# A change to a kernel

A Trainium2 kernel in raw Bass. Each change is traced through the code before it is run; then its result is given, and at the end why.

## The inputs

From the reference program:

~~~python
D_MODEL = 1024
BATCH = 1
SEQ = 256
DEPTH = 2
DEC_BATCH = 8
DEC_SEQ = 8
PAST_LEN = 1024
PAGE_SIZE = 128
N_EVEN = (DEPTH + 1) // 2
N_ODD = DEPTH // 2
HEAD_DIM = 64
BLK = 128
RMS_EPS = 1e-6
NEG = -1e30
A_Q_HEADS = D_MODEL // 128
A_KV_HEADS = A_Q_HEADS // 4
A_GQA = A_Q_HEADS // A_KV_HEADS
A_WINDOW = 128
A_Q_W = A_Q_HEADS * HEAD_DIM
A_KV_W = A_KV_HEADS * HEAD_DIM
B_WIDTH = D_MODEL // 2
B_GROUP_CH = 16
B_GROUPS = B_WIDTH // B_GROUP_CH
B_STATE = 64
C_WIDTH = D_MODEL // 2
C_BLOCKS = 8
C_BLOCK_W = C_WIDTH // C_BLOCKS
C_CONV = 4
C_POWER = 8.0
D_PAIRS = ((128, 1), (512, 4), (2048, 16))
D_N_GROUPS = 3
D_HEADS_PER = 4
D_QKV_W = D_N_GROUPS * D_HEADS_PER * HEAD_DIM
D_OUT_W = D_HEADS_PER * HEAD_DIM
T5_BUCKETS = 32
T5_MAX_DIST = 2048
T5_HEADS = A_Q_HEADS + D_N_GROUPS * D_HEADS_PER
MOE_GROUPS = 4
MOE_PER_GROUP = 4
MOE_EXPERTS = MOE_GROUPS * MOE_PER_GROUP
MOE_TOPK = 2
MOE_FF = 256
EVEN_IN = A_Q_W + 2 * A_KV_W + B_WIDTH
EVEN_OUT = A_Q_W + B_WIDTH
~~~

The reference program's inputs, by name, type and shape:

~~~text
x_prompt: float32 [1, 256, 1024]
x_sample: float32 [8, 8, 1024]
cache_a_kv: float32 [1, 8, 128, 2, 2, 64]
state_b: float32 [1, 8, 32, 64, 2]
state_c_h: float32 [1, 8, 512]
state_c_conv: float32 [1, 8, 3, 512]
cache_d_g0: float32 [1, 8, 128, 2, 4, 64]
cache_d_g1: float32 [1, 8, 512, 2, 4, 64]
cache_d_g2: float32 [1, 8, 1024, 2, 4, 64]
rel_table: float32 [32, 20]
norm_mix: float32 [2, 1024]
norm_ffn: float32 [2, 1024]
norm_final: float32 [1024]
w_in_even: float32 [1, 1024, 1280]
w_out_even: float32 [1, 1024, 1024]
sinks_a: float32 [1, 8]
s5_a_re: float32 [1, 32, 64]
s5_a_im: float32 [1, 32, 64]
s5_log_dt: float32 [1, 32]
s5_b_re: float32 [1, 32, 64, 16]
s5_b_im: float32 [1, 32, 64, 16]
s5_c_re: float32 [1, 32, 16, 64]
s5_c_im: float32 [1, 32, 16, 64]
s5_d: float32 [1, 512]
s5_glu_w: float32 [1, 512, 512]
s5_glu_b: float32 [1, 512]
w_in_odd: float32 [1, 1024, 3328]
w_out_odd: float32 [1, 768, 1024]
conv_w: float32 [1, 4, 512]
conv_b: float32 [1, 512]
gate_a_w: float32 [1, 8, 64, 64]
gate_a_b: float32 [1, 512]
gate_x_w: float32 [1, 8, 64, 64]
gate_x_b: float32 [1, 512]
lru_lambda: float32 [1, 512]
moe_router_g: float32 [2, 1024, 4]
moe_router_g_b: float32 [2, 4]
moe_router_e: float32 [2, 1024, 16]
moe_router_e_b: float32 [2, 16]
moe_w_gate: float32 [2, 16, 1024, 256]
moe_w_up: float32 [2, 16, 1024, 256]
moe_w_down: float32 [2, 16, 256, 1024]
~~~

## The kernel

This version passes the check below. Parts that the changes do not touch are left out, as marked.

~~~python
import math
from contextlib import ExitStack
import numpy as np
import concourse.bass as bass
from concourse import mybir
F32 = mybir.dt.float32
I32 = mybir.dt.int32
U32 = mybir.dt.uint32
BF16 = mybir.dt.bfloat16
ALU = mybir.AluOpType
ACT = mybir.ActivationFunctionType
AX = mybir.AxisListType
# ... lines 13 to 15 left out
SEQ, NB, NS = 256, 8, 8
TOK = SEQ + NB * NS
ROWS = (P, P, NB * NS)
# ... lines 19 to 23 left out
NCH = TOK // CH
PCH = SEQ // CH
# ... lines 26 to 41 left out
def bias_of(table, heads, dist, far, dil):
    ok = (0 <= dist) & (dist <= far) & (dist % dil == 0)
    where = np.array([bucket(d) for d in range(int(max(dist.max(), 0)) + 1)])[np.maximum(dist, 0)]
    picked = np.moveaxis(table[where][..., heads], -1, 0)
    return np.where(ok, picked, np.float32(BIG))
# ... lines 47 to 61 left out
        self.eng, self.sem, self.n = eng, sem, 0
    def __call__(self, ins):
        self.n += 1
        ins.then_inc(self.sem, 1)
        self.eng.wait_ge(self.sem, self.n)
class Core:
    def __init__(self, nc, ctx):
        self.nc, self.ctx = nc, ctx
        sb = lambda name, shape, dt=F32: ctx.enter_context(nc.sbuf_tensor(name, shape, dt))
        self.ring = sb("ring", [P, RING * SLOT])
        self.resid = sb("resid", [P, 3, D])
        self.xnT = sb("xnT", [P, KC, TOK])
        self.ident = sb("ident", [P, P])
        self.small = sb("small", [P, 40 + 4 * KC])
        self.cols = self.small[:, 0:40]
        self.gains = self.small[:, 40:].rearrange("p (l k) -> p l k", l=4)
        self.stat = sb("stat", [P, 16])
        self.AR = 28900
        self.arena = sb("arena", [P, self.AR])
        self.bank = [ctx.enter_context(nc.psum_tensor(f"bank{i}", [P, 512], F32)) for i in range(8)]
        self.ring_in = [nc.alloc_semaphore(f"ring_in{i}") for i in range(SLOTS)]
        self.xg_in = [nc.alloc_semaphore(f"xg_in{i}") for i in range(3)]
        self.y_out = [nc.alloc_semaphore(f"y_out{i}") for i in range(2)]
        self.items, self.need, self.temp, self.cleared = None, None, [], []
    def set_items(self, items):
        self.items, self.need = items, []
        landed = [0] * SLOTS
        for at, _, _ in items:
            landed[at] += 16
            self.need.append(landed[at])
    def load_item(self, sp, i):
        at, n, src = self.items[i]
        sp.dma_start(self.slot(i, n), src).then_inc(self.ring_in[at], 16)
    def sem(self, name):
        self.temp.append(self.nc.alloc_semaphore(name))
        return self.temp[-1]
    def keep_sem(self, name):
        return self.nc.alloc_semaphore(name)
    def recycle(self):
        for sem in self.cleared:
            self.nc.release_semaphore(sem)
        nums = sorted(sem.num for sem in self.temp)
        while nums:
            n = 1
# ... lines 106 to 133 left out
def norm_steps(c, block, name, gain, xn):
# ... lines 135 to 138 left out
    def _(act):
        for t, rows in enumerate(ROWS):
# ... lines 141 to 145 left out
    def _(dve):
# ... lines 147 to 151 left out
        for t, rows in enumerate(ROWS):
            v.tensor_scalar(xn[0:rows, t], c.resid[0:rows, t], c.stat[0:rows, 6 + t:7 + t], None,
                            ALU.mult).then_inc(xn_ok, 1)
        for t, rows in enumerate(ROWS):
# ... lines 156 to 162 left out
    def _(pe):
        for t, rows in enumerate(ROWS):
# ... lines 165 to 182 left out
def even_arena(c):
    t = {}
    ar = Carve(c.arena, c.AR)
    t["qT"], t["qS"], t["kT"], t["v"] = ar.take(4, SEQ), ar.take(NB, 32), ar.take(TOK), ar.take(3, P)
    t["uT"] = ar.take(4, TOK)
    late = ar.take(640)
    t["late"], t["fin_p"] = late[:, 0:LATE_COLS], late[:, LATE_COLS:LATE_COLS + 2 * PAIRS].rearrange("p (r j) -> p r j", r=2)
    t["oaT"] = ar.take(4, TOK)
    t["obT"] = ar.take(4, TOK)
# ... lines 192 to 232 left out
def even_mixer_block(c, x, ev, copies, zeroed):
# ... lines 234 to 258 left out
    braw, ct = (ev["in"][:, 3 * PAIRS + 512 * q:3 * PAIRS + 512 * (q + 1)].rearrange("p (r j c) -> p r j c", r=2, c=GC)
                for q in range(2))
    late = ev["late"]
    bs = late[:, 0:2 * SK].rearrange("p (v k) -> p v k", v=2)
    sinks, sinks_s = late[:, 2 * SK:2 * SK + A_H], late[:, 2 * SK + A_H:2 * SK + A_H + 2]
    state0 = late[:, 2 * SK + A_H + 2:LATE_COLS].rearrange("p (r b j) -> p r b j", r=2, b=NB)
    sm = [ev["small"][:, q] for q in range(30)]
    (dt, x1, th, turns, ca, cb, ex, r8, sn, cs, lr, li, n1, den, t1s, t2s, cr, ci) = sm[0:18]
    pa, pb = sm[18:20]
    st = {k: ev["st"][:, n] for n, k in enumerate("0S1")}
    bank = lambda name: c.bank[BANK_JOBS.index(name) % 8]
    def claim(pe, name):
        n = BANK_JOBS.index(name)
        if n >= 8:
            emptied(pe, BANK_JOBS[n - 8])
    def filled(eng, name):
        eng.wait_ge(full, BANK_JOBS.index(name) + 1)
    def emptied(eng, name):
        if name in ACT_JOBS:
            eng.wait_ge(a_empty, ACT_JOBS.index(name) + 1)
# ... lines 279 to 285 stand in the diff
            for t, src in enumerate((x["x_prompt"][0, 0:P, :], x["x_prompt"][0, P:SEQ, :],
                                     x["x_sample"].rearrange("b s d -> (b s) d"))):
                sp.dma_start(c.resid[0:ROWS[t], t, :], src).then_inc(ld_x[t], 16)
            sp.dma_start(c.small[:, :], x["small"]).then_inc(ld_small, 16)
            c.load_item(sp, IT_U)
            c.load_item(sp, IT_QKV)
            sp.dma_start(late, x["even_late"]).then_inc(ld_late, 16)
            sp.dma_start(kcT, x["kc_a"]).then_inc(ld_kc, 16)
            sp.dma_start(vc, x["vc_a"]).then_inc(ld_kc, 16)
            sp.dma_start(bias, x["bias_a"]).then_inc(ld_bias, 16)
            c.load_item(sp, IT_GLU)
            sp.wait_ge(u_out, 64)
            for s in range(CH):
                sp.dma_start(U[GC * (CH - 1 - s):GC * (CH - s)],
                             bass.AP(tensor=x["u_rows"].tensor, offset=s * NCH,
                                     ap=[[TOK, GC], [GC * TOK, G], [1, NCH]])).then_inc(u_in, 16)
            sp.wait_ge(wuu0, 1)
            emptied(sp, "tau")
            grid = wuu.rearrange("p (j two) m -> p j two m", two=2)
# ... lines 305 to 383 left out
        def _(pe):
            def project(name, lhs):
                claim(pe, name)
                for k in range(KC):
                    last = nc.tensor.matmul(bank(name)[:, 0:TOK], lhs(k), c.xnT[:, k, :], start=(k == 0), stop=(k == KC - 1))
# ... lines 389 to 392 left out
            for t, rows in enumerate(ROWS):
# ... lines 394 to 447 left out
            for half in range(2):
                for b in range(4):
                    for kv in range(2):
# ... lines 451 to 453 left out
                        last = nc.tensor.matmul(out_s[:, P:SK], qS[rows, 4 * half + b, :],
                                                kT[rows, SEQ + 32 * half:SEQ + 32 * half + 32], start=True, stop=True)
# ... lines 456 to 466 left out
            for t, rows in enumerate(ROWS):
# ... lines 468 to 546 left out
            for i in range(4):
                claim(pe, f"g{i}")
                for k in range(4):
                    last = nc.tensor.matmul(bank(f"g{i}")[:, 0:TOK], glu[:, k, i * P:(i + 1) * P], ygT[:, k, :],
# ... lines 551 to 561 left out
        def _(act):
# ... lines 563 to 571 left out
            def square(t):
                act.wait_ge(ld_x[t], 16)
                nc.scalar.activation(xn[0:ROWS[t], t], c.resid[0:ROWS[t], t], ACT.Square,
                                     accum_out=c.stat[0:ROWS[t], t:t + 1]).then_inc(sq_ok, 1)
# ... lines 576 to 585 left out
            for i in range(4):
                filled(act, f"u{i}")
                nc.scalar.copy(uT[:, i, :].rearrange("p (s n) -> p n s", s=CH),
                               bank(f"u{i}")[:, 0:TOK].rearrange("p (n s) -> p n s", s=CH)).then_inc(a_empty, 1)
# ... lines 590 to 594 left out
            def queries(i):
                filled(act, f"q{i}")
                nc.scalar.copy(qS.rearrange("p b (i s) -> p b i s", i=4)[:, :, i, :],
                               bank(f"q{i}")[:, SEQ:TOK].rearrange("p (b s) -> p b s", b=NB))
                nc.scalar.copy(qT[:, i, :], bank(f"q{i}")[:, 0:SEQ]).then_inc(a_empty, 1)
# ... lines 600 to 607 left out
            nc.scalar.copy(kT, bank("k")[:, 0:TOK]).then_inc(a_empty, 1)
# ... lines 609 to 612 left out
            act.dma_start(x["o_a_kT"], kT[:, P:TOK]).then_inc(out, 16)
# ... lines 614 to 629 left out
            exps("S", 4, lambda n: SS[:, n // 2, n % 2, :])
# ... lines 631 to 646 left out
            for i in range(4):
                filled(act, f"g{i}")
                nc.scalar.activation(yT[:, i], bank(f"g{i}")[:, 0:TOK], ACT.Sigmoid,
# ... lines 650 to 653 left out
        def _(dve):
# ... lines 655 to 682 left out
            def scale(t):
                dve.wait_ge(rs_ok, t + 1)
                v.tensor_scalar(xn[0:ROWS[t], t], c.resid[0:ROWS[t], t], c.stat[0:ROWS[t], 6 + t:7 + t], None,
                                ALU.mult).then_inc(xn_ok, 1)
            def gain(t):
                rows = ROWS[t]
# ... lines 689 to 825 left out
            for i in range(4):
                filled(dve, f"z{i}")
                v.scalar_tensor_tensor(yT[:, i], uT[:, i], c.cols[:, COL_D + i:COL_D + i + 1], bank(f"z{i}")[:, 0:TOK],
# ... lines 829 to 833 left out
            for half in range(2):
                last = v.tensor_copy(oaT[:, :, SEQ + 32 * half:SEQ + 32 * half + 32].rearrange("p i (b s) -> p i b s", b=4),
                                     bank("oT")[:, half * P:(half + 1) * P].rearrange("p (b i s) -> p i b s", b=4, i=4))
            last.then_inc(d_empty, 1)
            for i in range(4):
                emptied(dve, f"g{i}")
                v.tensor_tensor(obT[:, i].rearrange("p (n s) -> p s n", s=CH), yT[:, i].rearrange("p (s n) -> p s n", s=CH),
                                ygT[:, i].rearrange("p (s n) -> p s n", s=CH), ALU.mult).then_inc(o_ok, 1)
    c.recycle()
def out_norm_steps(c, block, name, parts, items, gain, xn, wr):
    nc = c.nc
    done, added = c.sem(name + "_pe"), c.sem(name + "_added")
    sq_ok, ms_ok, rstd_ok = c.sem(name + "_sq"), c.sem(name + "_ms"), c.sem(name + "_rstd")
    xn_ok, pe_t, own, turned = c.sem(name + "_xn"), c.sem(name + "_pe_t"), c.sem(name + "_own"), c.sem(name + "_turned")
    lg_pe = c.sem(name + "_pe_logits")
    n_parts = len(parts)
    where = {}
    for item, k0, n in items:
        w = c.slot(item)[:, 0:n * D].rearrange("p (k n) -> p k n", k=n)
        for k in range(n):
            where[k0 + k] = w[:, k, :]
# ... lines 855 to 860 stand in the diff
                                            where[k][:, h * 512:(h + 1) * 512], start=(k == 0), stop=(k == n_parts - 1))
                last.then_inc(done, 1)
        def turn(t):
            rows = ROWS[t]
            pe.wait_ge(xn_ok, t + 1)
            for h in range(2):
                for k in range(4):
                    last = nc.tensor.transpose(c.bank[2 * t + h][:, k * rows:(k + 1) * rows],
                                               xn[0:rows, t, (4 * h + k) * P:(4 * h + k + 1) * P], c.ident[0:rows, 0:rows])
                last.then_inc(pe_t, 1)
        def logits(t):
            pe.wait_ge(turned, 2 * t + 2)
            for q in range(KC):
                last = nc.tensor.matmul(c.bank[6][0:ROWS[t], 32 * t:32 * t + 20], c.xnT[:, q, t * P:t * P + ROWS[t]],
                                        wr[0][:, q, :], start=(q == 0), stop=(q == KC - 1))
            last.then_inc(lg_pe, 1)
        for item, _, _ in items:
            c.arrived(pe, item)
        project(0)
        project(1)
        pe.wait_ge(wr[1], wr[2])
        turn(0)
        logits(0)
        project(2)
        turn(1)
        logits(1)
        turn(2)
        logits(2)
    @block.scalar
    def _(act):
        for t, rows in enumerate(ROWS):
            act.wait_ge(added, 2 * t + 2)
            nc.scalar.activation(xn[0:rows, t], c.resid[0:rows, t], ACT.Square,
                                 accum_out=c.stat[0:rows, t:t + 1]).then_inc(sq_ok, 1)
            act.wait_ge(ms_ok, t + 1)
            nc.scalar.activation(c.stat[:, 6 + t:7 + t], c.stat[:, 3 + t:4 + t], ACT.Sqrt).then_inc(rstd_ok, 1)
    @block.vector
    def _(dve):
        v, link = nc.vector, Link(dve, own)
        def add(t):
# ... lines 901 to 907 stand in the diff
            v.reciprocal(c.stat[:, 3 + t:4 + t], c.stat[:, 3 + t:4 + t]).then_inc(ms_ok, 1)
            dve.wait_ge(rstd_ok, t + 1)
            v.tensor_scalar(xn[0:ROWS[t], t], c.resid[0:ROWS[t], t], c.stat[0:ROWS[t], 6 + t:7 + t], None,
                            ALU.mult).then_inc(xn_ok, 1)
        def apply_gain(t):
            rows = ROWS[t]
            for h in range(2):
                dve.wait_ge(pe_t, 2 * t + h + 1)
                v.tensor_tensor(c.xnT[:, 4 * h:4 * h + 4, t * P:t * P + rows],
                                c.bank[2 * t + h][:, 0:4 * rows].rearrange("p (k r) -> p k r", k=4),
                                c.gains[:, gain, 4 * h:4 * h + 4].unsqueeze(2).broadcast_to([P, 4, rows]), ALU.mult)\
                    .then_inc(turned, 1)
        add(0)
        normalise(0)
        add(1)
        apply_gain(0)
        normalise(1)
        add(2)
        apply_gain(1)
        normalise(2)
        apply_gain(2)
    return xn_ok, lg_pe, done
PAIR_ROWS = 2 * TOK
# ... lines 931 to 940 left out
def moe_arena(c):
# ... lines 942 to 949 left out
    t |= {"xgT": ar.take(2, KC, P), "sg": ar.take(2, FF), "hid": ar.take(2, FF), "hidT": ar.take(2, 2, P),
          "xg": ar.take(3, D), "yo": ar.take(2, D), "lg": ar.take(3, 20), "R_room": ar.take(3 * E_N * 2), "idx": ar.take(2, PAIR_N),
# ... lines 952 to 962 left out
def route_steps(c, block, x, layer, m, ld, xn_ok, lg_pe, done):
    nc = c.nc
    n = f"r{layer}_"
    rows_out = c.sem(n + "rows_out")
    own, earg, eok = c.sem(n + "own"), c.sem(n + "exp_arg"), c.sem(n + "exp")
    sel_ok, pos_pe, S_ok, idx_pe = c.sem(n + "sel"), c.sem(n + "pe_pos"), c.sem(n + "onehot"), c.sem(n + "pe_idx")
    k = m["k"]
    iota, tri, ones = k[:, 0:P], m["tri"][:, 0:P], m["tri"][:, P:2 * P]
    tri_ok = c.sem(n + "tri")
    first, early, late = ((IT_MOE0, (2,), (3, 4)), (IT_MOE1, (2, 3), (4,)))[layer]
    @block.sync
    def _(sp):
        sp.dma_start(m["route_in"], x["route_in"][layer]).then_inc(ld, 16)
        for e in early:
            c.load_item(sp, first + e)
        for t, rows in enumerate(ROWS):
            sp.wait_ge(xn_ok, t + 1)
            sp.dma_start(x["x_rows"][t * P:t * P + rows, :], m["xn"][0:rows, t]).then_inc(rows_out, 16)
            if t == 0:
                sp.wait_ge(done, 6)
                for e in late:
                    c.load_item(sp, first + e)
        sp.wait_ge(rows_out, 48)
    @block.gpsimd
    def _(pool):
        nc.gpsimd.memset(m["xg"], 0.0)
    @block.tensor
    def _(pe):
        pe.wait_ge(tri_ok, 1)
        pe.wait_ge(sel_ok, 1)
        for t in range(3):
            for s in range(t + 1):
                nc.tensor.matmul(c.bank[7][:, 16 * t:16 * t + 16], tri if s == t else ones, m["sum"][:, s, :],
                                 start=(s == 0), stop=(s == t))
        for s in range(3):
            last = nc.tensor.matmul(c.bank[7][:, 64:80], ones, m["sum"][:, s, :], start=(s == 0), stop=(s == 2))
        last.then_inc(pos_pe, 1)
        pe.wait_ge(S_ok, 3)
        for j in range(PAIR_N):
            for t in range(3):
                last = nc.tensor.matmul(c.bank[5][:, 8 * j:8 * j + 8],
                                        m["S"][:, t, 2 * j:2 * j + 2, :].rearrange("p e s -> p (e s)"),
                                        m["R"][:, t, 2 * j:2 * j + 2, :].rearrange("p e q -> p (e q)"),
                                        start=(t == 0), stop=(t == 2))
        last.then_inc(idx_pe, 1)
    @block.scalar
    def _(act):
        act.wait_ge(earg, 1)
# ... lines 1011 to 1014 left out
    def _(dve):
# ... lines 1016 to 1022 left out
        for t, rows in enumerate(ROWS):
# ... lines 1024 to 1066 left out
        v.tensor_copy(m["R"][:, :, :, 0], k[:, 3 * P:3 * P + 1].unsqueeze(2).broadcast_to([P, 3, E_N]))
# ... lines 1068 to 1070 left out
        link(v.tensor_copy(m["R"][:, :, :, 2], m["sel"][:, 1]))
# ... lines 1072 to 1076 left out
            v.tensor_tensor(m["S"][:, t], iota[:, 0:CAP].unsqueeze(1).broadcast_to([P, E_N, CAP]),
                            m["tmp"][:, t].unsqueeze(2).broadcast_to([P, E_N, CAP]), ALU.is_equal).then_inc(S_ok, 1)
# ... lines 1079 to 1097 left out
        v.tensor_scalar(off[:, 0], pq[:, 3], 0.0, SKIP, ALU.is_equal, ALU.mult)
        link(v.scalar_tensor_tensor(pq[:, 0], pq[:, 1], float(P), pq[:, 0], ALU.mult, ALU.add))
        link(v.scalar_tensor_tensor(off[:, 1], pq[:, 0], 2.0, off[:, 0], ALU.mult, ALU.add))
        link(v.tensor_tensor(off[:, 1], off[:, 1], pq[:, 2], ALU.add))
        link(v.tensor_tensor(off[:, 0], off[:, 0], pq[:, 0], ALU.add))
        link(v.tensor_copy(m["idx"].bitcast(U32), off))
def experts_block(c, x, layer, m, item0, zeroed):
    nc = c.nc
    n = f"x{layer}_"
    xg_in, y_out = c.xg_in, c.y_out
    xg_base = [16 * layer * len(range(i, PAIR_N, 3)) for i in range(3)]
    y_base = [16 * layer * len(range(i, PAIR_N, 2)) for i in range(2)]
    xt_pe, xt_ok = c.sem(n + "pe_xT"), c.sem(n + "xT")
    up_pe, sg_ok, hid_ok = c.sem(n + "pe_up"), c.sem(n + "silu"), c.sem(n + "hidden")
    ht_pe, ht_ok = c.sem(n + "pe_hT"), c.sem(n + "hT")
    dn_pe, yo_a, yo_b = c.sem(n + "pe_down"), c.sem(n + "yo_lo"), c.sem(n + "yo_hi")
    yp_in, own = [c.sem(f"{n}rows_in{t}") for t in range(3)], c.sem(n + "own")
    gather_idx, scatter_idx = m["idx"].bitcast(U32)[:, 0], m["idx"].bitcast(U32)[:, 1]
    xg, xgT, yo, sg, hid, hidT = m["xg"], m["xgT"], m["yo"], m["sg"], m["hid"], m["hidT"]
# ... lines 1117 to 1123 stand in the diff
                pool.wait_ge(yo_a, j + 1)
                pool.wait_ge(yo_b, j + 1)
                pool.indirect_dma_start(out=x["y_rows"], out_offset=bass.IndirectOffsetOnAxis(ap=scatter_idx[:, j:j + 1], axis=0),
                                        in_=yo[:, j % 2], in_offset=None, bounds_check=PAIR_ROWS - 1,
                                        oob_is_err=False).then_inc(y_out[j % 2], 16)
            pool.wait_ge(zeroed, 16)
            for j in range(PAIR_N):
                if j >= 3:
                    pool.wait_ge(xt_pe, j - 2)
                pool.indirect_dma_start(out=xg[:, j % 3], out_offset=None, in_=x["x_rows"],
                                        in_offset=bass.IndirectOffsetOnAxis(ap=gather_idx[:, j:j + 1], axis=0),
                                        bounds_check=TOK - 1, oob_is_err=False).then_inc(xg_in[j % 3], 16)
                if j >= 2:
                    scatter(j - 2)
            for j in range(PAIR_N - 2, PAIR_N):
                scatter(j)
        @block.sync
        def _(sp):
            for j in range(PAIR_N):
# ... lines 1143 to 1147 left out
            for t, rows in enumerate(ROWS):
# ... lines 1149 to 1151 left out
        def _(pe):
            def turn(j):
# ... lines 1154 to 1156 left out
                for q in range(KC):
                    last = nc.tensor.transpose(c.bank[q // 4][:, (q % 4) * P:(q % 4 + 1) * P], xg[:, j % 3, q * P:(q + 1) * P],
# ... lines 1159 to 1213 left out
        def _(dve):
            v, link = nc.vector, Link(dve, own)
            def turned(j):
# ... lines 1217 to 1219 left out
                for h in range(2):
                    v.tensor_tensor(xgT[:, j % 2, 4 * h:4 * h + 4, :],
                                    c.bank[h][:, :].rearrange("p (k r) -> p k r", k=4),
                                    c.gains[:, 2 + layer, 4 * h:4 * h + 4].unsqueeze(2).broadcast_to([P, 4, P]), ALU.mult)\
# ... lines 1224 to 1231 left out
                    turned(j + 1)
                dve.wait_ge(dn_pe, j + 1)
                if j >= 2:
                    dve.wait_ge(y_out[j % 2], y_base[j % 2] + 16 * (j // 2))
                v.tensor_copy(yo[:, j % 2, 512:D], c.bank[5][:, :]).then_inc(yo_b, 1)
            for t, rows in enumerate(ROWS):
                dve.wait_ge(yp_in[t], 16)
                for q in range(2):
                    r = c.resid[0:rows, t]
                    link(v.scalar_tensor_tensor(r, m["yp"][0:rows, t, q * D:(q + 1) * D], m["ok"][0:rows, q, t:t + 1], r,
                                                ALU.mult, ALU.add))
    c.recycle()
def overflow_block(c, x, layer, m):
    nc = c.nc
    n = f"v{layer}_"
    w_in, up_pe, sg_ok, hid_ok = c.sem(n + "w"), c.sem(n + "pe_up"), c.sem(n + "silu"), c.sem(n + "hid")
    hid2, ht_pe, ht_ok, dn_pe, added = c.sem(n + "hid_gated"), c.sem(n + "pe_hT"), c.sem(n + "hT"), c.sem(n + "pe_down"), c.sem(n + "added")
    wov = m["wov"]
    gu = wov[:, 0:KC * 2 * FF].rearrange("p (k n) -> p k n", k=KC)
# ... lines 1251 to 1257 stand in the diff
                with sp.Fori(0, E_N) as e:
                    sp.wait_ge(added, 3 * e + 1)
                    sp.dma_start(wov, x["w_moe"][layer, bass.ds(e, 1)].rearrange("o p n -> (o p) n")).then_inc(w_in, 16)
        @block.tensor
        def _(pe):
            with pe.If(overflow(pe) > 0):
                with pe.Fori(0, E_N) as e:
                    pe.wait_ge(w_in, 16 * e + 16)
                    for t, rows in enumerate(ROWS):
                        pe.wait_ge(added, 3 * e + t + 1)
                        for q in range(KC):
                            last = nc.tensor.matmul(c.bank[2][0:rows, :], c.xnT[:, q, t * P:t * P + rows], gu[:, q, :],
                                                    start=(q == 0), stop=(q == KC - 1))
                        last.then_inc(up_pe, 1)
                        pe.wait_ge(hid2, 3 * e + t + 1)
                        for q in range(2):
                            last = nc.tensor.transpose(c.bank[4][:, q * P:(q + 1) * P], m["hid"][:, 0, q * P:(q + 1) * P], c.ident[:, :])
                        last.then_inc(ht_pe, 1)
                        pe.wait_ge(ht_ok, 3 * e + t + 1)
# ... lines 1277 to 1282 left out
        def _(act):
            with act.If(overflow(act) > 0):
                with act.Fori(0, E_N) as e:
                    for t, rows in enumerate(ROWS):
# ... lines 1287 to 1289 left out
                        nc.scalar.copy(m["hidT"][:, 0].rearrange("p k m -> p (k m)"), c.bank[4][:, 0:2 * P]).then_inc(ht_ok, 1)
        @block.vector
        def _(dve):
            with dve.If(overflow(dve) > 0):
                v = nc.vector
                v.tensor_copy(m["zero"][:, 0:1], m["gov"][:, 0, 0:1]).then_inc(added, 1)
                with dve.Fori(0, E_N) as e:
                    for t, rows in enumerate(ROWS):
                        dve.wait_ge(sg_ok, 3 * e + t + 1)
                        v.tensor_tensor(m["hid"][0:rows, 0], m["sg"][0:rows, 0], c.bank[2][0:rows, FF:2 * FF], ALU.mult)\
                            .then_inc(hid_ok, 1)
                        dve.wait_ge(hid_ok, 3 * e + t + 1)
                        v.tensor_tensor(m["hid"][0:rows, 0], m["hid"][0:rows, 0],
                                        m["gov"][0:rows, t, bass.ds(e, 1)].broadcast_to([rows, FF]), ALU.mult).then_inc(hid2, 1)
                        dve.wait_ge(dn_pe, 3 * e + t + 1)
                        for h in range(2):
                            r = c.resid[0:rows, t, h * 512:(h + 1) * 512]
                            ins = v.tensor_tensor(r, c.bank[5 + h][0:rows, :], r, ALU.add)
                        ins.then_inc(added, 1)
# ... lines 1309 to 1315 stand in the diff
    c.recycle()
    experts_block(c, x, layer, m, IT_MOE0 if layer == 0 else IT_MOE1, zeroed)
    overflow_block(c, x, layer, m)
NKEY = 2 * 512 + P
NALL = NKEY + 3 * 32
NCHUNK = NKEY // P
CACHE_OUTS = sum(1 + min(w, SEQ) // P for w, _ in WIN)
LOADS = 6 * 16
def odd_arena(c):
    ar = Carve(c.arena, c.AR)
    t = {"kT": ar.take(6, TOK),
         "vt": ar.take(3, 768), "ocT": ar.take(4, TOK), "odT": ar.take(2, TOK),
         "qbd": ar.take(2, 3, NB, 32),
         "bs": ar.take(NALL)}
    t["after_keep"] = ar.at
    t["qT"] = ar.take(6, SEQ)
    t["bias"] = ar.take(12, 2 * P)
    t["work"] = ar.at
    t["xp"] = ar.take(4, SEQ + 3)
    t["xs"] = ar.take(4, NB, NS + 3)
    t["gT"] = ar.take(4, TOK)
    t["ktok"] = ar.take(3, 768)
    t["free"] = ar.at
    t["K"] = c.arena[:, c.AR - 2 * NCHUNK * 256:c.AR].rearrange("p (b n f) -> p b n f", b=2, f=256)
    return t
# ... lines 1341 to 1347 stand in the diff
            sp.dma_start(od["bias"], x["bias_d"]).then_inc(od["bias_in"], 16)
            sp.dma_start(od["bs"], x["bs_d"]).then_inc(od["bias_in"], 16)
    c.recycle()
def caches_out(x, sp, half, rows_of, out_d):
    for g in range(3):
        w_p = min(WIN[g][0], SEQ)
        cols = slice(256 * g, 256 * g + 256)
        for t in range(2):
            at = t * P - (SEQ - w_p)
            if at >= 0:
                sp.dma_start(x[f"o_d{g}_p"][0, 0, at:at + P, half].rearrange("w h d -> w (h d)"),
                             rows_of[:, t, cols]).then_inc(out_d, 16)
        sp.dma_start(x[f"o_d{g}_s"][0, :, CACHE[g] - NS:CACHE[g], half].rearrange("b s h d -> b s (h d)"),
                     rows_of[0:64, 2, cols]).then_inc(out_d, 16)
def odd_in_rglru_block(c, x, od):
    nc = c.nc
    unit, evac, k_out, zero_ok = c.sem("b2_unit"), c.sem("b2_evac"), c.sem("b2_k_out"), c.sem("b2_zero")
    units = [("x", i) for i in range(4)] + [("g", i) for i in range(4)] + [("q", i) for i in range(6)] \
        + [("k", i) for i in range(6)] + [("t", i) for i in range(6)] + [("v", i) for i in range(6)]
    item = {"x": IT_XR, "g": IT_GATE, "q": IT_Q, "k": IT_K, "v": IT_V}
    then = {"x": IT_K, "g": IT_V, "q": IT_OUT_O, "k": IT_MOE1, "v": IT_MOE1 + 1}
    w = {kind: c.slot(it)[:, 0:KC * (512 if kind in "xg" else 768)].rearrange("p (k n) -> p k n", k=KC)
         for kind, it in item.items()}
    GATE_AFTER = 8
    first = {kind: [u[0] for u in units].index(kind) for kind in "xgqkvt"}
    ar = Carve(c.arena, c.AR, od["free"])
    xp, xs, gT = od["xp"], od["xs"], od["gT"]
    xc, r, a = ar.take(4, TOK), ar.take(4, TOK), ar.take(4, TOK)
    ig, th = ar.take(4, TOK), ar.take(4, TOK)
    ga, gx = ar.take(4, P), ar.take(4, P)
    srow = ar.take(512)[0:32]
    h0T, sp_, st = ar.take(4, NB), ar.take(6, 4), ar.take(4, 36)
    orow = ar.take(512)[0:36]
    ocT = od["ocT"]
    ld, lr_zero, own = c.sem("lr_load"), c.sem("lr_zero"), c.sem("lr_own")
    st_pe, conv_ok, gate_pe = c.sem("lr_pe_state"), c.sem("lr_conv"), c.sem("lr_pe_gate")
    sg_ok, earg, e_ok = c.sem("lr_sigmoid"), c.sem("lr_exp_arg"), c.sem("lr_exp")
# ... lines 1385 to 1391 stand in the diff
            sp.dma_start(srow[24:32], x["state_c_h"][0]).then_inc(ld, 16)
            sp.wait_ge(lr_zero, 1)
            for w, name in ((ga, "gate_a_w"), (gx, "gate_x_w")):
                for par in range(2):
                    sp.dma_start(w[64 * par:64 * par + 64, :, 64 * par:64 * par + 64],
                                 x[name][0].rearrange("(i two) j k -> j two i k", two=2)[:, par]).then_inc(ld, 16)
            for kind, after in (("x", "g"), ("g", "q"), ("q", "k"), ("k", "t"), ("v", None)):
                if kind == "v":
                    sp.wait_ge(evac, first["v"])
                    caches_out(x, sp, 0, od["ktok"], k_out)
                    sp.wait_ge(row_ok, 1)
                    sp.dma_start(x["o_h_p"][0], orow[0:1]).then_inc(out, 16)
                    sp.dma_start(x["o_h_s"][0], orow[1:9]).then_inc(out, 16)
                    sp.dma_start(x["o_c_p"][0, 0], orow[9:12]).then_inc(out, 16)
                    sp.dma_start(x["o_c_s"][0].rearrange("b j c -> (b j) c"), orow[12:36]).then_inc(out, 16)
                sp.wait_ge(unit, first[after] if after else len(units))
                c.load_item(sp, then[kind])
            sp.wait_ge(out, 64)
            sp.wait_ge(k_out, 16 * CACHE_OUTS)
# ... lines 1411 to 1417 left out
        def _(pe):
            def gates(i):
# ... lines 1420 to 1424 left out
                nc.tensor.matmul(c.bank[6][:, 0:TOK], ga[:, i, :], xc[:, i, :], start=True, stop=True)
                nc.tensor.matmul(c.bank[7][:, 0:TOK], gx[:, i, :], xc[:, i, :], start=True, stop=True).then_inc(gate_pe, 1)
            for n, (kind, i) in enumerate(units):
# ... lines 1428 to 1445 left out
                if kind == "t":
                    t, rows = i // 2, ROWS[i // 2]
# ... lines 1448 to 1450 left out
                for k in range(KC if kind != "t" else 0):
                    kw = dict(start=(k == 0), stop=(k == KC - 1))
                    if kind == "v":
                        t, c0, m = i // 2, (i % 2) * 512, (512, 256)[i % 2]
                        last = nc.tensor.matmul(bank[0:ROWS[t], 0:m], c.xnT[:, k, t * P:t * P + ROWS[t]],
                                                w[kind][:, k, c0:c0 + m], **kw)
                    else:
                        last = nc.tensor.matmul(bank[:, 0:TOK], w[kind][:, k, i * P:(i + 1) * P], c.xnT[:, k, :], **kw)
# ... lines 1459 to 1464 left out
        def _(act):
# ... lines 1466 to 1468 left out
            for n, (kind, i) in enumerate(units):
                act.wait_ge(unit, n + 1)
                ps = c.bank[n % 6]
                if kind == "x":
                    nc.scalar.copy(od["xp"][:, i, 3:SEQ + 3], ps[:, 0:SEQ])
                    ins = nc.scalar.copy(od["xs"][:, i, :, 3:], ps[:, SEQ:TOK].rearrange("p (b s) -> p b s", b=NB))
                elif kind == "g":
                    ins = nc.scalar.activation(od["gT"][:, i, :], ps[:, 0:TOK], ACT.Gelu_apprx_tanh)
                elif kind == "q":
                    nc.scalar.copy(od["qT"][:, i, :], ps[:, 0:SEQ])
                    g, t = i // 2, i % 2
                    for par in range(2):
                        rows = slice(64 * par, 64 * par + 64)
                        ins = nc.scalar.copy(od["qbd"][rows, t, g, :, 16 * t + 8 * par:16 * t + 8 * par + 8],
                                             ps[rows, SEQ:TOK].rearrange("p (b s) -> p b s", b=NB))
                elif kind in "tv":
                    t, c0, m = i // 2, (i % 2) * 512, (512, 256)[i % 2]
                    ins = nc.scalar.copy(od["ktok" if kind == "t" else "vt"][0:ROWS[t], t, c0:c0 + m], ps[0:ROWS[t], 0:m])
                else:
                    ins = nc.scalar.copy(od["kT"][:, i, :], ps[:, 0:TOK])
                ins.then_inc(evac, 1)
                if n in range(GATE_AFTER, GATE_AFTER + 8, 2):
                    g = (n - GATE_AFTER) // 2
                    act.wait_ge(gate_pe, g + 1)
                    nc.scalar.activation(r[:, g], c.bank[6][:, 0:TOK], ACT.Sigmoid,
                                         bias=c.cols[:, COL_GA_B + g:COL_GA_B + g + 1])
                    nc.scalar.activation(ig[:, g], c.bank[7][:, 0:TOK], ACT.Sigmoid,
# ... lines 1496 to 1504 left out
        def _(dve):
# ... lines 1506 to 1523 left out
            ps = c.bank[6][:, 0:P].rearrange("p (i n) -> p i n", i=4)
            for i in range(4):
                v.tensor_copy(xs[:, i, :, 0:3], ps[:, i, 0:24].rearrange("p (b j) -> p b j", b=NB))
            v.tensor_copy(h0T, ps[:, :, 24:32]).then_inc(st_sb, 1)
# ... lines 1528 to 1530 left out
            for i in range(4):
                cw = [c.cols[:, COL_CONV_W + 4 * t + i:COL_CONV_W + 4 * t + i + 1] for t in range(4)]
                out_p, out_s = xc[:, i, 0:SEQ], xc[:, i, SEQ:TOK].rearrange("p (b s) -> p b s", b=NB)
                v.tensor_scalar(out_p, xp[:, i, 0:SEQ], cw[0], c.cols[:, COL_CONV_B + i:COL_CONV_B + i + 1], ALU.mult, ALU.add)
                link(v.tensor_scalar(out_s, xs[:, i, :, 0:NS], cw[0], c.cols[:, COL_CONV_B + i:COL_CONV_B + i + 1], ALU.mult, ALU.add))
                for t in range(1, 4):
                    v.scalar_tensor_tensor(out_p, xp[:, i, t:t + SEQ], cw[t], out_p, ALU.mult, ALU.add)
# ... lines 1538 to 1553 left out
            starts = lambda ap: ap[:, :, SEQ:TOK].rearrange("p i (b s) -> p i b s", b=NB)[:, :, :, 0]
# ... lines 1555 to 1562 left out
            v.tensor_copy(st[:, :, 0:1], r[:, :, SEQ - 1:SEQ])
            v.tensor_copy(st[:, :, 1:9], r[:, :, SEQ:TOK].rearrange("p i (b s) -> p i b s", b=NB)[:, :, :, NS - 1])
            v.tensor_copy(st[:, :, 9:12], xp[:, :, SEQ:SEQ + 3])
# ... lines 1566 to 1571 left out
def load_cache(x, eng, dst, b, half, done):
    row = 2 * D_H * HD
    eng.dma_start(dst[:, 0:4, :], x["cache_d_g1"][0, b].rearrange("(n p) t h d -> p n t (h d)", p=P)[:, :, half, :]).then_inc(done, 16)
    for n in range(4):
        eng.dma_start(dst[:, 4 + n, :], bass.AP(tensor=x["cache_d_g2"].tensor,
                                                offset=(b * CACHE[2] + 256 * n) * row + half * row // 2,
                                                ap=[[16 * row, 16], [row, 8], [1, row // 2]])).then_inc(done, 16)
    eng.dma_start(dst[:, 8, :], x["cache_d_g0"][0, b].rearrange("p t h d -> p t (h d)")[:, half, :]).then_inc(done, 16)
def attn_d_prompt_block(c, x, od):
    nc = c.nc
    qT, kT, vt, bias, odT = od["qT"], od["kT"], od["vt"], od["bias"], od["odT"]
    ar = Carve(c.arena, c.AR - 2 * NCHUNK * 256, od["work"])
    S = [ar.take(4, 3, P), ar.take(4, 3, 2 * P)]
    PT = [ar.take(4, 3, P), ar.take(4, 6, P)]
    st = [ar.take(3, 4) for _ in range(2)]
    kb = (1, 2)
    sc_pe = [c.sem(f"dp_pe_scores{t}") for t in range(2)]
    sc_ok = [c.sem(f"dp_scores{t}") for t in range(2)]
    arg, ex, p_ok = ([c.sem(f"dp_{w}{t}") for t in range(2)] for w in ("arg", "exp", "probs"))
    t_pe, t_ok, o_pe = ([c.sem(f"dp_{w}{t}") for t in range(2)] for w in ("pe_turned", "turned", "pe_out"))
    own = c.sem("dp_own")
    def score_banks(t, h):
        if t == 0:
            return [(h, 0, 3)]
        b = (4, 6, 0, 2)[h]
# ... lines 1597 to 1603 stand in the diff
            for b in range(2):
                load_cache(x, sp, od["K"][:, b], b, 0, od["k_in"][b])
        @block.tensor
        def _(pe):
            def scores(t, h):
                rows = slice(64 * (h % 2), 64 * (h % 2) + 64)
                for bank, g0, n in score_banks(t, h):
                    for g in range(g0, g0 + n):
                        w = kb[t] * P
                        last = nc.tensor.matmul(c.bank[bank][:, (g - g0) * w:(g - g0 + 1) * w],
                                                qT[rows, 2 * g + h // 2, t * P:(t + 1) * P], kT[rows, 2 * g + h // 2, 0:w],
                                                start=True, stop=True)
                last.then_inc(sc_pe[t], 1)
            def turn(t):
                pe.wait_ge(p_ok[t], 1)
                n = 0
                for h in range(4):
                    for g in range(3):
                        for k in range(kb[t]):
# ... lines 1623 to 1686 left out
                link(v.reciprocal(st[t][:, 2], st[t][:, 2]))
                rows = S[t].rearrange("p h g k -> p h (g k)")
                v.tensor_tensor(rows, rows, st[t][:, 2].unsqueeze(2).broadcast_to([P, 4, 3 * kb[t] * P]), ALU.mult)\
                    .then_inc(p_ok[t], 1)
    c.recycle()
def attn_d_sample_block(c, x, od):
    nc = c.nc
    kT, vt, qbd, bs, odT, K = od["kT"], od["vt"], od["qbd"], od["bs"], od["odT"], od["K"]
    ar = Carve(c.arena, c.AR - 2 * NCHUNK * 256, od["after_keep"])
    V = ar.take(4, NCHUNK, 256)
    kcT = ar.take(2, NKEY)
    S, PT, PTn = ar.take(NALL), ar.take(NCHUNK, P), ar.take(2, 3, P)[0:64]
    st = ar.take(2, 3)
    rows_o = ar.take(256)
    k_in = od["k_in"]
    v_in = [c.sem(f"ds_v_in{b}") for b in range(4)]
    kt_pe, kt_a, kt_v, sc_pe, sc_ok = (c.sem("ds_pe_kT"), c.sem("ds_kT_act"), c.sem("ds_kT_dve"), c.sem("ds_pe_scores"),
                                       c.sem("ds_scores"))
    arg, ex, t_pe, t_ok, t_new = (c.sem("ds_" + w) for w in ("arg", "exp", "pe_turned", "turned", "turned_new"))
# ... lines 1706 to 1712 stand in the diff
                sp.wait_ge(kt_pe, 5 * (b - 1))
                load_cache(x, sp, K[:, b % 2], b, 0, k_in[b % 2])
            for b in range(4):
                load_cache(x, sp, V[:, b], b, 1, v_in[b])
                keys(b + 2)
            for b in range(6, NB):
                keys(b)
            sp.wait_ge(o_pe, 1)
            for b in range(4):
                load_cache(x, sp, V[:, b], 4 + b, 1, v_in[b])
            sp.wait_ge(od["v_out"], 16 * CACHE_OUTS)
        @block.tensor
        def _(pe):
            def turn_keys(b):
                pe.wait_ge(k_in[b % 2], LOADS * (b // 2 + 1))
                if b >= 1:
                    pe.wait_ge(kt_a, 3 * b)
                    pe.wait_ge(kt_v, 2 * b)
                for n, (t, q) in enumerate(banks5):
# ... lines 1732 to 1738 left out
            def scores(b):
# ... lines 1740 to 1745 left out
                for bank, at, g, rhs in [(5, 0, 1, lambda t: kcT[:, t, 0:512]), (6, 0, 2, lambda t: kcT[:, t, 512:1024]),
                                         (7, 0, 0, lambda t: kcT[:, t, 1024:NKEY])] + \
                        [(7, P + 32 * g, g, lambda t, g=g: kT[:, 2 * g + t, SEQ + 32 * (b // 4):SEQ + 32 * (b // 4) + 32])
# ... lines 1749 to 1809 left out
        def _(dve):
# ... lines 1811 to 1819 left out
            for half in range(2):
# ... lines 1821 to 1834 left out
                link(v.reciprocal(st[:, half, 2:3], st[:, half, 2:3]))
                dve.wait_ge(t_pe, half + 1)
                dve.wait_ge(z_ok, 1)
                v.tensor_copy(PTn[32 * half:32 * half + 32, half].rearrange("p g k -> p (g k)"), c.bank[3][0:32, 0:3 * P])\
                    .then_inc(t_new, 1)
                dve.wait_ge(o_pe, half + 1)
                v.tensor_scalar(rows_o, c.bank[4][:, 0:256], st[:, half, 2:3], None, ALU.mult).then_inc(row_ok, 1)
                dve.wait_ge(ot_pe, half + 1)
                ps = c.bank[5][:, 0:256].rearrange("p (t b m) -> p t b m", t=2, b=4)
                for par in range(2):
                    rows = slice(64 * par, 64 * par + 64)
                    for t in range(2):
                        ins = v.tensor_copy(odT[rows, t, SEQ + 32 * half:SEQ + 32 * half + 32].rearrange("p (b s) -> p b s", b=4),
                                            ps[rows, t, :, 16 * t + 8 * par:16 * t + 8 * par + 8])
                ins.then_inc(o_ok, 1)
    c.recycle()
def final_block(c, x, copies, n_copies):
    nc = c.nc
    g = c.arena[:, 0:D]
# ... lines 1854 to 1860 stand in the diff
            for t, dst in enumerate((x["y_p"][0, 0:P], x["y_p"][0, P:SEQ], x["y_s"].rearrange("b s d -> (b s) d"))):
                sp.wait_ge(y_ok, t + 1)
                sp.dma_start(dst, y[0:ROWS[t], t]).then_inc(out, 16)
            sp.wait_ge(out, 48)
            sp.wait_ge(copies, n_copies)
        @block.scalar
        def _(act):
            for t, rows in enumerate(ROWS):
                nc.scalar.activation(y[0:rows, t], c.resid[0:rows, t], ACT.Square, accum_out=c.stat[0:rows, t:t + 1]).then_inc(sq_ok, 1)
            act.wait_ge(ms_ok, 1)
            nc.scalar.activation(c.stat[:, 6:9], c.stat[:, 3:6], ACT.Sqrt).then_inc(rs_ok, 1)
        @block.vector
        def _(dve):
            v, link = nc.vector, Link(dve, own)
            dve.wait_ge(sq_ok, 3)
            link(v.tensor_scalar(c.stat[:, 3:6], c.stat[:, 0:3], 1.0 / D, EPS, ALU.mult, ALU.add))
            v.reciprocal(c.stat[:, 3:6], c.stat[:, 3:6]).then_inc(ms_ok, 1)
            dve.wait_ge(rs_ok, 1)
            dve.wait_ge(ld, 16)
            for t, rows in enumerate(ROWS):
                v.scalar_tensor_tensor(y[0:rows, t], c.resid[0:rows, t], c.stat[0:rows, 6 + t:7 + t], g[0:rows], ALU.mult,
                                       ALU.mult).then_inc(y_ok, 1)
def program(nc, x):
    with ExitStack() as ctx:
        c = Core(nc, ctx)
        c.set_items(ring_items(x))
        x["u_rows"] = nc.dram_tensor("u_rows", (4 * P, TOK), F32, kind="Internal").ap()
        x["x_rows"] = nc.dram_tensor("x_rows", (TOK, D), F32, kind="Internal").ap()
# ... lines 1889 to 1995 left out
~~~

## The check

Each version is built for the chip and then run in the instruction-level simulator with its race detector on. The run must end, and the outputs must be finite and agree with the reference within bounds. A version can fail by a data race, a semaphore race, a deadlock, NaN or inf, wrong values, a read of memory that it has not written, or a refusal by the build. The simulator fills memory that was never written with NaN and refuses most reads of bytes that still belong to an earlier tile.

## Change 1, to the kernel above

~~~diff
--- before.py
+++ after.py
@@ -279,7 +279,7 @@
         else:
             eng.wait_ge(d_empty, DVE_JOBS.index(name) + 1)
     group = lambda j, par: 2 * j + par
-    with nc.Block() as block:
+    with nc.Block(no_gpsimd_drain=True) as block:
         @block.sync
         def _(sp):
             sp.dma_start(ev["in"], x["even_in"]).then_inc(ld_in, 16)
@@ -855,6 +855,13 @@
     @block.tensor
     def _(pe):
         def project(t):
+            if t == 2:
+                for k in range(n_parts):
+                    for h in range(2):
+                        last = nc.tensor.matmul(c.bank[4][64 * h:64 * h + 64, :], parts[k][:, SEQ:TOK],
+                                                where[k][:, h * 512:(h + 1) * 512], start=(k == 0), stop=(k == n_parts - 1))
+                last.then_inc(done, 2)
+                return
             for h in range(2):
                 for k in range(n_parts):
                     last = nc.tensor.matmul(c.bank[2 * t + h][0:ROWS[t], :], parts[k][:, t * P:t * P + ROWS[t]],
@@ -901,7 +908,8 @@
             for h in range(2):
                 dve.wait_ge(done, 2 * t + h + 1)
                 r = c.resid[0:ROWS[t], t, h * 512:(h + 1) * 512]
-                v.tensor_tensor(r, c.bank[2 * t + h][0:ROWS[t], :], r, ALU.add).then_inc(added, 1)
+                ps = c.bank[2 * t + h][0:ROWS[t], :] if t < 2 else c.bank[4][64 * h:64 * h + 64, :]
+                v.tensor_tensor(r, ps, r, ALU.add).then_inc(added, 1)
         def normalise(t):
             dve.wait_ge(sq_ok, t + 1)
             link(v.tensor_scalar(c.stat[:, 3 + t:4 + t], c.stat[:, t:t + 1], 1.0 / D, EPS, ALU.mult, ALU.add))
@@ -1117,7 +1125,7 @@
     after = {j: [item0 + e for e in (2 * j + 5, 2 * j + 6) if e < E_N] for j in range(PAIR_N)}
     if layer == 0:
         after[6], after[7] = [IT_XR, IT_Q], [IT_GATE]
-    with nc.Block() as block:
+    with nc.Block(no_gpsimd_drain=True) as block:
         @block.gpsimd
         def _(pool):
             def scatter(j):
@@ -1251,7 +1259,7 @@
     dn = wov[:, KC * 2 * FF:SLOT].rearrange("p (k n) -> p k n", k=2)
     def overflow(eng):
         return eng.value_load(m["cnt"].bitcast(I32)[0:1, :], min_val=0, max_val=TOK)
-    with nc.Block() as block:
+    with nc.Block(no_gpsimd_drain=True) as block:
         @block.sync
         def _(sp):
             with sp.If(overflow(sp) > 0):
@@ -1309,7 +1317,7 @@
     c.recycle()
 def out_and_moe(c, x, layer, name, parts, items, zeroed):
     m = moe_arena(c)
-    with c.nc.Block() as block:
+    with c.nc.Block(no_gpsimd_drain=True) as block:
         ld = c.sem(name + "_router_in")
         xn_ok, lg_pe, done = out_norm_steps(c, block, name, parts, items, 2 + layer, m["xn"], (m["wr"], ld, ROUTER_LOADS))
         route_steps(c, block, x, layer, m, ld, xn_ok, lg_pe, done)
@@ -1341,7 +1349,7 @@
 def odd_norm_block(c, x, od):
     st = Carve(c.arena, c.AR, od["work"])
     xn = st.take(3, D)
-    with c.nc.Block() as block:
+    with c.nc.Block(no_gpsimd_drain=True) as block:
         norm_steps(c, block, "n1", 1, xn)
         @block.sync
         def _(sp):
@@ -1385,7 +1393,7 @@
     la_ok, a_ok, sq_arg, sq_ok = c.sem("lr_log_a"), c.sem("lr_a"), c.sem("lr_sqrt_arg"), c.sem("lr_sqrt")
     fin_ok, fin_pe, row_ok, out = c.sem("lr_final"), c.sem("lr_pe_final"), c.sem("lr_rows"), c.sem("lr_out")
     st_sb = c.sem("lr_state_rows")
-    with nc.Block() as block:
+    with nc.Block(no_gpsimd_drain=True) as block:
         @block.sync
         def _(sp):
             sp.dma_start(srow[0:24], x["state_c_conv"][0].rearrange("b j c -> (b j) c")).then_inc(ld, 16)
@@ -1597,7 +1605,7 @@
         return [(b, 0, 2), (b + 1, 2, 1)]
     def turn_place(t, n):
         return (4 if t == 0 else 0) + n // 4, (n % 4) * P
-    with nc.Block() as block:
+    with nc.Block(no_gpsimd_drain=True) as block:
         @block.sync
         def _(sp):
             caches_out(x, sp, 1, vt, od["v_out"])
@@ -1706,7 +1714,7 @@
     o_pe, o_ok, own, z_ok = c.sem("ds_pe_out"), c.sem("ds_out"), c.sem("ds_own"), c.sem("ds_zero")
     row_ok, ot_pe = c.sem("ds_out_rows"), c.sem("ds_pe_out_turned")
     banks5 = [(t, q) for t in range(2) for q in range(2)]
-    with nc.Block() as block:
+    with nc.Block(no_gpsimd_drain=True) as block:
         @block.sync
         def _(sp):
             def keys(b):
@@ -1854,7 +1862,7 @@
     y = c.arena[:, D:4 * D].rearrange("p (t d) -> p t d", t=3)
     ld, sq_ok, ms_ok, rs_ok = c.sem("f_gain"), c.sem("f_sq"), c.sem("f_ms"), c.sem("f_rstd")
     y_ok, out, own = c.sem("f_y"), c.sem("f_out"), c.sem("f_own")
-    with nc.Block() as block:
+    with nc.Block(no_gpsimd_drain=True) as block:
         @block.sync
         def _(sp):
             sp.dma_start(g, bass.AP(tensor=x["norm_final"].tensor, offset=0, ap=[[0, P], [1, D]])).then_inc(ld, 16)
~~~

### Trace

1. The diff, hunk by hunk.
 - `even_mixer_block`: `nc.Block()` becomes `nc.Block(no_gpsimd_drain=True)`. No buffer or index changes.
 - `out_norm_steps`, PE: a new branch of `project(t)` for t = 2. Both 512-column halves go to `c.bank[4]`, at partitions 0:64 and 64:128, with one `then_inc(done, 2)`.
 - `out_norm_steps`, DVE: `add(2)` reads `c.bank[4][64 * h:64 * h + 64, :]`.
 - `experts_block`, `overflow_block`, `out_and_moe`, `odd_norm_block`, `odd_in_rglru_block`, `attn_d_prompt_block`, `attn_d_sample_block`, `final_block`: the same Block flag. Among their printed bodies, Pool work stands in `experts_block` (indirect DMAs) and `out_and_moe` (`memset(m["xg"], 0.0)`).

2. Shapes of the new matmul. ROWS[2] = 64, SEQ = 256, TOK = 320. The old stationary slice at t = 2 was columns 256 to 319; `parts[k][:, SEQ:TOK]` is the same 64 columns. The moving operand is `where[k][:, h * 512:(h + 1) * 512]`, unchanged, N = 512. The output is 64 partitions by 512 fp32 = 2048 bytes, exactly one bank. Output starts are 0 and 64. The Trainium skill (TensorE page) lets an output's start partition choose the column tile at 0/32/64/96, and 64 columns from 64 end at 128. The shapes are legal.

3. Does the interleaving of two open accumulation groups in one bank lose partial sums? Issue order: k=0 h=0 start, k=0 h=1 start, k=1 h=0, k=1 h=1, and so on to k = n_parts-1. The PSUM page says that a start matmul clears bits over its bank and only the 32-partition quadrants that it writes. The h=0 start clears quadrants 0 and 1; the h=1 start clears quadrants 2 and 3. At k=1, h=0 finds its bits set by its own k=0 and adds. At the last k the same holds for each half. Both M values are multiples of 32, so no quadrant is shared. The sums survive.

4. Can the two column tiles collide in bank 4? The page warns about different row tiles writing one bank. Both halves use the same rows of the array, since `parts[k]` and `where[k]` are sliced only in the free dimension. Different column tiles on disjoint partitions are allowed. No collision arises.

5. Semaphore `done`. project(0) brings 1, 2; project(1) brings 3, 4; project(2) formerly 5, 6, now one step 4 to 6. Waits: add(0) takes 1, 2; add(1) takes 3, 4; add(2) takes 5 and 6. A wait for at least 5 is met only by the jump to 6. The sync wait `sp.wait_ge(done, 6)` in `route_steps` is reached too. Value 6 means that all projections have read their weight slots, because the increment is on the last matmul and matmuls complete in program order. The late `load_item` calls therefore stay behind the weight reads. Is an increment of 2 legal on a matmul? The overview says compute semaphores increment by 1, while the DMA page counts multiples only for DMAs. `then_inc` takes an amount, and no printed line shows a builder limit of 1, so this remains a small refusal risk.

6. Does DVE read bank 4 while PE still writes it? With a separate increment after h=0 it could have, although in other quadrants. Here `add(2)` h=0 waits for 5, which first holds at 6, after the h=1 group. PE then runs `turn(1)` on banks 2 and 3, and `logits(1)` on bank 6. `turn(2)` writes bank 4 on all 128 partitions, columns 0:256, and bank 5. It waits `xn_ok >= 3`, incremented in `normalise(2)`. That needs `sq_ok` 3, which ACT gives after `added >= 6`, and both adds of t = 2 count into `added`. Both bank 4 reads complete first.

7. Does any reader still expect data in bank 5? The only printed reader between project(2) and turn(2) was `add(2)` h=1, now moved to bank 4. `apply_gain(2)` reads bank 5 after `pe_t >= 6`, columns 0:256, which `turn(2)` writes. Every byte read has a writer.

8. Operands of the changed add. For h=1: input PSUM partitions 64:128, input SBUF `c.resid[0:64, 2, 512:1024]`, output the same SBUF range. Does the partition shift break a rule? The Vector page's refusal compares start partitions of SBUF inputs, and here there is only one SBUF tensor input. Its hang clause also needs two SBUF tensor inputs. At most one input is in PSUM, which holds. The sample block already moves `c.bank[3][0:32, 0:3 * P]` to partitions 32:64 when half = 1, although with a copy. Row r of the bank half lands on resid row r, as intended.

9. Neighbours on DVE: `add(2)` h=0 and h=1 write disjoint columns of resid. The next DVE work is `apply_gain(1)`, on banks 2 and 3. ACT's Square of resid waits for `added` 6. Nothing new is unordered.

10. The Block flag. Blocks with no Pool work, their own or left unfinished by an earlier block, lose nothing that a Pool drain ordered. In `experts_block` each gather increments `xg_in` and each scatter `y_out`; these are kept semaphores, and the next layer's bases `16 * layer * len(...)` expect them to carry on. The last scatters must land before the `yp` loads; that sync wait stands in left-out lines (1143 to 1147), inside the same block, so the block's end never supplied it. Each gather is consumed by PE through a hidden wait likewise.

11. The memset. `nc.gpsimd.memset(m["xg"], 0.0)` carries no semaphore, and the next block's Pool queue issues `indirect_dma_start(out=xg[:, j % 3], ...)` after only `pool.wait_ge(zeroed, 16)`. Is the memset complete by then? Formerly the block's exit drain covered it. Issue order on Pool does not prove completion, and for the memset `zeroed` is no signal. If the exit barrier has no Pool drain of its own, memset and gather both write xg unordered: a data race. The language's description of an all-engine barrier includes "drain+wait across 5 engines", which would still cover the memset. The Block exit code is not printed, so what exactly the flag drops stays open. In time the memset, issued at the block's start, precedes the whole routing chain.

12. `c.recycle()` releases and clears temporary semaphores. The printed Pool increments go to kept semaphores only, so no late Pool increment can meet a clear. Pool's waits on `yo_a`, `yo_b` and `xt_pe` are finished by the sequencer before it leaves the block.

13. Weighing. The arithmetic change closes everywhere: quadrants, counts, bank reuse and operands. The riskiest access is the first gather into xg after the unsignalled memset, which rests on the barrier at block exit still draining Pool. If it does not, a data race is the first failure. The increment by 2 is a lesser doubt. No printed line establishes a failure, so the forecast is a pass with a real reserve for the race.

Verdict before the run: it passes the check (chance of passing: 64 in 100).

### Result

The version failed with a data race.

~~~text
RaceCondition: Single-core race (core 0)
WRITE(arena) without proper synchronization with prior op WRITE(arena) which is Pool instruction #102, but this WRITE is only synchronized with Pool instructions through #92. The current op is SDMA packets on SWDGE queue 0 (qPoolDynamic) engines 0,1,2,3,4,5,6,7,8,9,10,11,12,13,14,15 (#9 on engine 0).
Prior Instruction I-1455 :  PL Memset out=[dt.float32@arena_set+9024:[[28900, 128], [1, 3072]]] mode=Const constant=0 
Current Instruction I-1650 :  PL DMACopy out=[dt.float32@arena_set+9024:[[28900, 128], [1, 1024]]] in=[dt.float32@x_rows_set:[[1024, 320], [1, 1024]], dt.uint32@arena_set+14300:[[28900, 128], [1, 1]], R[Pool_val_319_1648]] queue=qPoolDynamic mode=Copy oob_is_err=False cce_op=AluOpType.bypass single_packet=False ant_dge_precooked=False  update:S[xg_in0]+=16
~~~

## Trying a fix

Step 11 found it: Pool #102, `Memset` I-1455, is the xg memset in `route_steps`; I-1650 is the `xg_in0` gather. `out_and_moe`'s new `no_gpsimd_drain=True` exposes it. A waited increment beside the memset orders every gather and keeps the flag.

~~~diff
--- before.py
+++ after.py
@@ -978,4 +978,5 @@
     iota, tri, ones = k[:, 0:P], m["tri"][:, 0:P], m["tri"][:, P:2 * P]
     tri_ok = c.sem(n + "tri")
+    xg_zero = c.sem(n + "xg_zero")
     first, early, late = ((IT_MOE0, (2,), (3, 4)), (IT_MOE1, (2, 3), (4,)))[layer]
     @block.sync
@@ -994,5 +995,6 @@
     @block.gpsimd
     def _(pool):
-        nc.gpsimd.memset(m["xg"], 0.0)
+        nc.gpsimd.memset(m["xg"], 0.0).then_inc(xg_zero, 1)
+        pool.wait_ge(xg_zero, 1)
     @block.tensor
     def _(pe):
~~~

Pool now passes `wait_ge(xg_zero, 1)` only after the memset completes, so all later gathers, in both layers, follow it. One more temporary semaphore is allocated per layer and goes through `c.recycle()`; no other count changes. The wait depends only on its own memset, so it cannot deadlock. The reserve is for unsignalled Pool work likely to stand in left-out lines of another block that lost its drain. Chance of passing: 80 in 100.

The patched version passed the check.

The passing run confirms that `xg_zero` closes the reported race, and no second fault showed; the patched version was not run on a chip. The patch cures the fault: Pool waits for the memset's own completion. All the block flags and the bank 4 projection stay. Given up is Pool's freedom to leave the `out_and_moe` block before that memset completes. The reserve about left-out Pool work was a guess that the run did not bear out.

## Why change 1 failed

Completion of a Pool instruction gates what waits on its semaphore and does not hold back the next Pool instruction, and other Q7 cores may still be writing when that one starts: so the Trainium skill's GPSIMD page. Before the change, going by the flag's name, the Pool drain at the exit of `Block()` ordered the memset before the gathers; the code of that exit is not printed. On a chip the memset starts well before the routing chain ends, so actual harm is unclear; not run.

The trace in hindsight. Step 11 found the right pair and asked the right question. It then leaned on "drain+wait across 5 engines", which describes the back edge of a loop, not the exit of a `Block`, and on the memset's early start, which is time and not an order. Step 13 then rested the pass on a "barrier at block exit still draining Pool", although the flag's name, `no_gpsimd_drain`, says that this drain is what goes.

The doubt in step 5 about `last.then_inc(done, 2)` is closed by the patched version, which keeps that line and builds. Steps 3, 4, 6, 7 and 8 on bank 4 agree with the code and the PSUM page; the patched version keeps those lines too.

To carry over. When a block loses its Pool drain, list each Pool instruction in it. Before the next conflicting access to its bytes, one by a DMA issued from Pool included, look for something that orders its completion: a wait, direct or through a chain, or another drain. Where that instruction is compute, such as this memset, a `then_inc` that nothing waits for, an early start, or Pool's queue order before such an access does not stand in for that.
